# A change to a kernel

A Trainium2 kernel in Tile for eight cores. Each change is traced through the code before it is run; then its result is given, and at the end why.

## The inputs

From the reference program:

~~~python
D_MODEL = 1024
BATCH = 1
SEQ = 1024
DEPTH = 1
HEAD_DIM = 64
BLOCK = 128
A_Q_HEADS = 6
A_KV_HEADS = 2
WINDOW = 128
A_WIDTH = A_Q_HEADS * HEAD_DIM
A_KV_WIDTH = A_KV_HEADS * HEAD_DIM
B_HEADS = 4
B_WIDTH = B_HEADS * HEAD_DIM
DECAY_RANK = 64
ICLR_RANK = 64
GATE_RANK = 128
GN_EPS = 64e-5
C_HEADS = 6
C_WIDTH = C_HEADS * HEAD_DIM
MIX_WIDTH = A_WIDTH + B_WIDTH + C_WIDTH
A_COLS = A_WIDTH + 2 * A_KV_WIDTH
B_COLS = 3 * B_WIDTH + DECAY_RANK + ICLR_RANK + GATE_RANK
C_COLS = 3 * C_WIDTH
IN_COLS = A_COLS + B_COLS + C_COLS
NUM_BUCKETS = 32
MAX_EXACT = NUM_BUCKETS // 2
MAX_DISTANCE = 128
N_EXPERTS = 16
N_GROUPS = 4
EXPERTS_PER_GROUP = N_EXPERTS // N_GROUPS
TOP_K = 2
D_FF_EXPERT = 256
LN_EPS = 1e-5
ALPHA = (2 * DEPTH) ** 0.25
BETA_INIT = (8 * DEPTH) ** -0.25
kernel_name = "hybrid_swa_rwkv7_stickbreak_grouped_moe"
_drawn_inputs = setup_float32
def setup_float32(seed: int = 0) -> dict:
    key = jax.random.key(0)
    ks = iter(jax.random.split(key, 40))
    f32 = jnp.float32
    L = DEPTH
    nrm = lambda shape, s: jax.random.normal(next(ks), shape, f32) * s
    uni = lambda shape, lo, hi: jax.random.uniform(next(ks), shape, f32, lo, hi)
    return {
        "x": nrm((BATCH, SEQ, D_MODEL), 1.0),
        "ln0_g": 1.0 + nrm((D_MODEL,), 0.02),
        "ln0_b": nrm((D_MODEL,), 0.02),
        "w_in": nrm((L, D_MODEL, IN_COLS), D_MODEL ** -0.5),
        "w_out": nrm((L, MIX_WIDTH, D_MODEL), MIX_WIDTH ** -0.5 * BETA_INIT),
        "sinks": nrm((L, A_Q_HEADS), 0.5),
        "rel_bias": nrm((NUM_BUCKETS, A_Q_HEADS), 0.5),
        "shift_mu": uni((L, B_COLS), 0.0, 1.0),
        "decay_w0": uni((L, B_WIDTH), -6.0, -1.0),
        "decay_up": nrm((L, DECAY_RANK, B_WIDTH), 0.5 * DECAY_RANK ** -0.5),
        "iclr_a0": nrm((L, B_WIDTH), 0.1),
        "iclr_up": nrm((L, ICLR_RANK, B_WIDTH), ICLR_RANK ** -0.5),
        "gate_up": nrm((L, GATE_RANK, B_WIDTH), GATE_RANK ** -0.5),
        "k_k": 0.85 + nrm((L, B_WIDTH), 0.05),
        "k_a": 1.0 + nrm((L, B_WIDTH), 0.05),
        "r_k": nrm((L, B_HEADS, HEAD_DIM), 0.1),
        "lnx_g": 1.0 + nrm((L, B_WIDTH), 0.02),
        "lnx_b": nrm((L, B_WIDTH), 0.02),
        "ln1_g": 1.0 + nrm((L, D_MODEL), 0.02),
        "ln1_b": nrm((L, D_MODEL), 0.02),
        "router_w": nrm((D_MODEL, N_EXPERTS), D_MODEL ** -0.5),
        "router_bias": nrm((N_EXPERTS,), 0.01),
        "w_gate": nrm((L, N_EXPERTS, D_MODEL, D_FF_EXPERT), D_MODEL ** -0.5),
        "w_up": nrm((L, N_EXPERTS, D_MODEL, D_FF_EXPERT), D_MODEL ** -0.5),
        "w_down": nrm((L, N_EXPERTS, D_FF_EXPERT, D_MODEL), D_FF_EXPERT ** -0.5 * BETA_INIT),
        "ln2_g": 1.0 + nrm((L, D_MODEL), 0.02),
        "ln2_b": nrm((L, D_MODEL), 0.02),
    }
def setup_float32(seed=0):
    import zlib
    import numpy as np
    out = dict(_drawn_inputs(seed))
    spreads = {}
    factors = {'sinks': 8.0,
     'decay_up': 3.05,
     'iclr_a0': 2.899,
     'lnx_g': 4.725,
     'lnx_b': 4.782,
     'ln2_g': 2.802,
     'ln2_b': 2.803}
    for name, (base, spread) in spreads.items():
        noise = np.random.default_rng([zlib.crc32(name.encode()), seed]).standard_normal(out[name].shape)
        drawn = base * np.exp(spread * noise) if base else spread * noise
        out[name] = __import__('jax').numpy.asarray(drawn.astype(out[name].dtype))
    for name, factor in factors.items():
        out[name] = (out[name] * factor).astype(out[name].dtype)
    return out
def setup_inputs():
    return {k: jnp.asarray(v).astype(jnp.bfloat16) for k, v in setup_float32(0).items()}
~~~

## The kernel

This version passes the check below. Parts that the changes do not touch are left out, as marked.

~~~python
import math
import ml_dtypes
import numpy as np
import concourse.bass as bass
from concourse import mybir
F32 = mybir.dt.float32
BF = mybir.dt.bfloat16
F16 = mybir.dt.float16
FR = mybir.dt.float32r
AF = mybir.ActivationFunctionType
ALU = mybir.AluOpType
AX = mybir.AxisListType
GROUPS = [list(range(8))]
ALPHA = 2.0 ** 0.25
NEG = -30000.0
C0 = math.exp(-0.5)
CAP = 32
def input_shard_spec():
    e8 = ("core_a", "core_b", "hbm")
    return {
        "w_gate": (None, e8, None, None),
        "w_up": (None, e8, None, None),
        "w_down": (None, e8, None, None),
    }
def _bucket(dist):
    d = np.maximum(dist, 1).astype(np.float32)
    large = 16 + (np.log(d / np.float32(16)) / np.float32(math.log(8.0)) * np.float32(16)).astype(np.int32)
    large = np.minimum(large, 31)
    return np.where(dist < 16, dist, large)
def _consts():
# ... lines 31 to 33 left out
    ui = (p <= f).astype(np.float32)
    ident = np.eye(128, dtype=np.float32)
# ... lines 36 to 42 left out
    parts = {
# ... lines 44 to 49 left out
        "iota": np.tile(np.arange(1, 129, dtype=np.float32)[None, :], (128, 1)),
# ... lines 51 to 58 left out
    return np.concatenate(list(parts.values()), 1).astype(np.float16), off, oh[0:33].astype(np.float16)
def _percore():
    t = np.zeros((8, 128, 32), np.float32)
    for c in range(8):
        for kb in range(8):
            t[c, :, kb] = 0.0 if kb < c else NEG
        t[c, :, 8] = NEG if c == 0 else 0.0
        t[c, :, 9] = 0.0 if c == 0 else 1.0
        for i in range(1, 8):
            t[c, :, 10 + i] = 1.0 if i == c else 0.0
    return t.reshape(1024, 32)
def kernel(tc, ins, outs):
    nc = tc.nc
    V, S, G, T, SP = nc.vector, nc.scalar, nc.gpsimd, nc.tensor, nc.sync
# ... lines 73 to 82 left out
    skew_d = nc.dram_tensor("skew", [6, 384], F16)
    import contextlib
    es = contextlib.ExitStack()
    with es:
        cp = es.enter_context(tc.sbuf_pool(name="cp", bufs=1))
        wk = es.enter_context(tc.sbuf_pool(name="wk", bufs=2))
        psB = es.enter_context(tc.psum_pool(name="psB", bufs=2))
        psS = es.enter_context(tc.psum_pool(name="psS", bufs=3))
        psO = es.enter_context(tc.psum_pool(name="psO", bufs=1))
        p1 = tc.sbuf_pool(name="p1", bufs=1)
        cur = [p1.__enter__()]
        PERS = {"rwh", "csb", "wrA", "hO", "aI", "cb", "prm", "pc", "rw", "rbias", "wo", "wg", "wu", "wd", "g1b", "b1b", "g2b", "b2b",
# ... lines 95 to 97 left out
        TOP = {"x2", "xh", "wB", "spt", "ssum"}
        def sb(shape, dt, name):
            return (cp if name in PERS else xpool[0] if name in TOP else cur[0]).tile(shape, dt, name=name)
        def big():
            return psB.tile([128, 2, 512], F32, name="big")
        def sm(shape=(128, 512), dt=F32):
            return psS.tile(list(shape), dt, name="sm")
        def after(a, b):
            tc.add_manual_dep(a.ins, b.ins.name, mybir.DependencyInfo(mybir.DependencyClass.NoSync, mybir.DependencyReason.DATA), reason="issue order")
        pid = SP.partition_id()
        pidA = S.partition_id()
        x2 = sb([128, 2, 1024], BF, "x2")
        SP.dma_start(out=x2[:, 1, 0:512], in_=ins["x"][0, bass.ds(pid * 128, 128), 0:512])
        S.dma_start(out=x2[:, 1, 512:1024], in_=ins["x"][0, bass.ds(pidA * 128, 128), 512:1024])
        cb = sb([128, cb_np.shape[1]], F16, "cb")
        SP.dma_start(out=cb[:, 0:128], in_=cb_d[:, 0:128])
        prm = sb([32, 128], BF, "prm")
        prm2 = sb([18, 128], BF, "prm2")
        prow = {}
        r = 0
        def ldp(nm, n, q, tile, base):
            nonlocal r
            src = ins[nm]
            if nm == "r_k":
                src = src[0].rearrange("h d -> (h d)")
            elif len(src.shape) == 2:
                src = src[0]
            else:
                src = src[:]
            q.dma_start(out=tile[r - base:r - base + n, :], in_=src.rearrange("(n p) -> n p", p=128))
            prow[nm] = r
            r += n
# ... lines 130 to 133 left out
        pc = sb([128, 32], F32, "pc")
        def ldB(c_, q):
            q.dma_start(out=wB[:, :, c_ * 256:(c_ + 1) * 256], in_=wv[:, :, 640 + c_ * 256:640 + (c_ + 1) * 256])
        ldp("ln0_g", 8, S, prm, 0)
        ldp("ln0_b", 8, S, prm, 0)
        SP.dma_start(out=x2[:, 0], in_=ins["x"][0, bass.ds(((pid + 7) % 8) * 128, 128), :])
# ... lines 140 to 147 left out
        S.dma_start(out=rb[0:32, :], in_=ins["rel_bias"][:, :])
        S.dma_start(out=oh[:], in_=oh_d[:, :])
        ups = sb([128, 256], BF, "ups")
        SP.dma_start(out=ups[0:64], in_=ins["decay_up"][0])
        SP.dma_start(out=ups[64:128], in_=ins["iclr_up"][0])
        ldB(3, SP)
        SP.dma_start(out=pc[:], in_=pc_d[bass.ds(pid * 128, 128), :])
        ldB(1, SP)
        SP.dma_start(out=cb[:, 128:], in_=cb_d[:, 128:])
# ... lines 157 to 164 left out
        gup = sb([128, 256], BF, "gup")
        SP.dma_start(out=gup[:], in_=ins["gate_up"][0])
        wos = sb([128, 1024], BF, "wos")
        tri = sb([128, 256], F16, "tri")
        SP.dma_start(out=tri[:], in_=tri_d[:, :])
        for q in range(2):
            SP.dma_start(out=wA[:, :, q * 320:(q + 1) * 320], in_=wv[:, :, q * 320:(q + 1) * 320])
        def row_bc(ap, n, name, dt=BF):
            t = sb([128, n], dt, name)
            return t, SP.dma_start(out=t[:], in_=ap.partition_broadcast(128))
        snk, _ = row_bc(ins["sinks"][0], 6, "snk")
        lxg, _ = row_bc(ins["lnx_g"][0], 256, "lxg")
        lxb, _ = row_bc(ins["lnx_b"][0], 256, "lxb")
        rw = sb([128, 8, 16], BF, "rw")
        SP.dma_start(out=rw[:], in_=ins["router_w"].rearrange("(k p) n -> p k n", p=128))
        rbias, _ = row_bc(ins["router_bias"][:], 16, "rbias")
        late = {"kv": [], "mn": []}
        wo = sb([128, 8, 1024], BF, "wo")
        wg = sb([128, 8, 2, 256], BF, "wg")
        wu = sb([128, 8, 2, 256], BF, "wu")
        wd = sb([128, 2, 2, 1024], BF, "wd")
        def C(name, a=0, b=None):
            o, n = coff[name]
            return cb[:, o + a:o + (n if b is None else b)]
        ident = C("ident")
# ... lines 190 to 195 left out
        last = {}
        def rstd_of(var, n, eps, name):
            t = wk.tile([128, n], F32, name="rs_" + name)
            q = (G if name == "ln0" else V).tensor_scalar(t[:], var, eps, None, ALU.add)
            if name == "ln0" and "pow" in last:
                after(q, last["pow"])
            r_ = wk.tile([128, n], F32, name="rr_" + name)
            last["pow"] = G.tensor_tensor(r_[:], t[:], nhalf[:, 0:n], ALU.pow)
            return r_
        skt = sb([6, 384], F16, "skt")
        ps = sm()
        T.matmul(ps[0:6, 0:384], lhsT=rb[0:33, :], rhs=oh[:], start=True, stop=True)
        S.activation(skt[:], ps[0:6, 0:384], AF.Copy)
        SP.dma_start(out=skew_d[:, :], in_=skt[:])
        Bm = sb([128, 6, 256], F16, "Bm")
        flat = skew_d[:, :].rearrange("h f -> (h f)")
        SP.dma_start(out=Bm[:], in_=bass.AP(flat.tensor, 0, [[1, 128], [384, 6], [1, 256]]))
# ... lines 213 to 225 left out
        par = sb([128, 50], F32, "par")
        identb = sb([128, 128], BF, "identb")
        G.tensor_copy(identb[:], ident)
        pps = psS.tile([128, 32], BF, name="sm")
        T.transpose(pps[:], prm[:], identb[0:32, 0:32])
        S.activation(par[:, 0:32], pps[:], AF.Copy)
        def P(nm, i, n=1):
            return par[:, prow[nm] + i:prow[nm] + i + n]
        hO = sb([128, 8, 129], F16, "hO")
        hP = sb([128, 8, 128], F16, "hP")
        tpo = [psS.tile([128, 4, 128], F16, name="sm") for q in range(2)]
# ... lines 237 to 248 left out
        tpp = psS.tile([128, 8, 128], F16, name="sm")
# ... lines 250 to 275 left out
        sxg = sb([128, 128], F16, "sxg")
# ... lines 277 to 280 left out
        for mm in (6, 7, 2, 3, 0, 1, 4, 5):
# ... lines 282 to 284 left out
            tmp = wk.tile([128, 128], F32, name="shtmp")
# ... lines 286 to 310 left out
        pw_cm.__exit__(None, None, None)
        x_cm = tc.sbuf_pool(name="x", bufs=1, reuse_waits="tile")
        xpool[0] = x_cm.__enter__()
        lb = sb([128, 2, 4], F32, "lb")
# ... lines 315 to 319 left out
        for mm in range(2):
            S.activation(Em[:, mm], Lx[:, mm], AF.Exp, scale=C0 / 2, bias=lb[:, mm, 0:1])
        for mm in range(2):
# ... lines 323 to 326 left out
        for mm in range(2):
# ... lines 328 to 334 left out
        for mm in range(2):
            T.matmul(nps[:, mm * 128:(mm + 1) * 128], lhsT=nbc[:, 2 * mm:2 * mm + 2].rearrange("p a b -> p (a b)"), rhs=idr[:], start=True, stop=True)
        kp = sb([128, 2, 128], F32, "kp")
        for mm in range(2):
# ... lines 339 to 343 left out
        lK = sb([128, 2, 128], FR, "lK")
        lB = sb([128, 2, 128], FR, "lB")
        rA = sb([128, 2, 256], FR, "rA")
        V.scalar_tensor_tensor(aE[:], sg[:, 2:4], 1.0, Em[:, :, 1:129], ALU.add, ALU.mult)
        for mm in range(2):
            V.scalar_tensor_tensor(u1[:, mm], pB[:, 2 + mm], par2[:, 10 + mm:11 + mm], aE[:, mm], ALU.mult, ALU.mult)
        for mm in range(2):
# ... lines 351 to 355 left out
        D1 = sb([128, 2, 64], FR, "D1")
        D2 = sb([128, 2, 64], FR, "D2")
        dW = sb([128, 2, 64], F16, "dW")
        for mm in range(2):
# ... lines 360 to 362 left out
        vt = sb([128, 256], F16, "vt")
        tp = psS.tile([128, 256], F16, name="sm")
        for mm in range(2):
            T.transpose(tp[:, mm * 128:(mm + 1) * 128], vT[:, mm], ident)
        S.activation(vt[:], tp[:], AF.Copy)
        hp = lambda h: (h // 2, slice(64 * (h % 2), 64 * (h % 2) + 64))
        hc = lambda h: slice(h * 64, (h + 1) * 64)
        HG = ((0, 2), (1, 3))
        Pt = [None, None]
        msu_sl = cb[:, coff["su"][0]:coff["su"][0] + 256].rearrange("p (x b) -> p x b", x=2).unsqueeze(2).broadcast_to([128, 2, 2, 128])
        for g in range(2):
# ... lines 374 to 378 left out
            Pt[g] = wk.tile([128, 4, 128], F16, name="P%d" % g)
# ... lines 380 to 389 left out
        for g in range(2):
            zz_[g] = psO.tile([128, 512], F32, name="acc") if g else sm()
# ... lines 392 to 394 left out
            for j, h in enumerate(HG[g]):
                T.matmul(zz_[g][:, j * 128 + 64:j * 128 + 128], lhsT=Gk[:, h], rhs=vt[:, hc(h)], start=False, stop=False, skip_group_check=True)
        def evict(g, o, i):
            if g:
                S.activation(o, i, AF.Copy)
            else:
                V.tensor_copy(o, i)
        for lev in range(7):
            for g in range(2):
                pcur = Pt[g]
                zb = wk.tile([128, 2, 128], F16, name="zb%d" % g)
# ... lines 406 to 415 left out
                if lev < 6:
                    Pt[g] = wk.tile([128, 4, 128], F16, name="P%d" % g)
                    w_ = 512 if lev < 5 else 256
                    evict(g, Pt[g][:].rearrange("p a b -> p (a b)")[:, 0:w_], pn[:, 0:w_])
        pq = sb([128, 4, 128], F16, "pq")
        for g in range(2):
            evict(g, pq[:, g::2], zz_[g][:, 0:256].rearrange("p (a b) -> p a b", a=2))
        TB = sb([128, 4, 2, 64], F16, "TB")
# ... lines 424 to 430 left out
        ps = sm()
# ... lines 432 to 440 left out
        mnA = sb([64, 8, 512], F16, "mnA")
        with tc.collective(replica_groups=GROUPS, shared_outs=[mnA[:]], sems=1) as cc:
            (rv,) = cc.sems
            late["mn"].append(cc.remote_dma_broadcast_einops(mnA[:], mn[:].rearrange("p a b -> p (a b)"), remote_sem=rv, repeat="R p f -> S p R f"))
            cc.wait_inc(rv, 16, acquire=[mnA[:]])
        qcB = sb([128, 3, 2, 128], F16, "qcB")
        G.memset(qcB[:], 0.0)
        kv = sb([128, 2, 384], F16, "kv")
        ps = big()
        for mm in range(3):
# ... lines 451 to 459 left out
        ps = big()
        for mm in range(3):
# ... lines 462 to 467 left out
        with tc.collective(replica_groups=GROUPS, shared_outs=[kvA[:]], sems=1, stream="kv") as cc:
            (rv,) = cc.sems
            late["kv"].append(cc.remote_dma_broadcast_einops(kvA[:], kv[:].rearrange("p a b -> p (a b)"), remote_sem=rv, repeat="R p f -> S p R f"))
            cc.wait_inc(rv, 16, acquire=[kvA[:]])
        qaT = sb([128, 3, 128], F16, "qaT")
        kaT = sb([128, 256], F16, "kaT")
        va = sb([128, 2, 128], F16, "va")
        V.tensor_scalar(Bm[:, :, 0:128], Bm[:, :, 0:128], pc[:, 8:9], None, ALU.add)
        ps = big()
# ... lines 477 to 480 left out
        for mm in range(3):
# ... lines 482 to 486 left out
        ps = big()
        for b in range(2):
            for i in range(8):
                T.matmul(ps[:, 0, b * 128:(b + 1) * 128], lhsT=(hO[:, i, 1:129] if b else hP[:, i]), rhs=wA[:, i, 512:640], start=(i == 0), stop=(i == 7))
        S.activation(va[:].rearrange("p a b -> p (a b)"), ps[:, 0, 0:256], AF.Copy)
        spt = sb([128, 8, 768], F16, "spt")
        ssum = sb([128, 8, 768], F16, "ssum")
        def zmm(dst, j):
            for p_ in range(3):
                lt = kv[:, 0, p_ * 128:(p_ + 1) * 128] if j == 0 else kvA[:, 7 - j, p_ * 128:(p_ + 1) * 128]
                T.matmul(dst[:, p_ // 2, (p_ % 2) * 256:(p_ % 2) * 256 + 256], lhsT=lt, rhs=qcB[:, p_].rearrange("p a b -> p (a b)"), start=(p_ != 1), stop=False, skip_group_check=True)
            if j == 0:
                for o, n in ((0, 4), (1, 2)):
                    T.matmul(dst[:, o, 0:n * 128].rearrange("p (a b) -> p a b", a=n), lhsT=ident, rhs=C("negtri").unsqueeze(1).broadcast_to([128, n, 128]), start=False, stop=False, skip_group_check=True)
        flat6 = lambda t: t[:].rearrange("p a b -> p (a b)")[:, 0:768]
        v2 = lambda ap: ap.rearrange("p (o f) -> p o f", o=2)
        for j in range(8):
            zz = big()
            zmm(zz, j)
            bias = 0.0 if j == 0 else pc[:, 7 - j:8 - j]
            lastsp = S.activation(spt[:, j], flat6(zz), AF.Softplus, bias=bias)
            if j == 1:
                V.tensor_copy(ssum[:, 1], spt[:, 0])
            elif j > 1:
                V.tensor_tensor(ssum[:, j], ssum[:, j - 1], spt[:, j - 1], ALU.add)
        mixT = sb([128, 8, 128], F16, "mixT")
        mx = sb([128, 6], F32, "mx")
        nmx = sb([128, 6], F32, "nmx")
        den = sb([128, 6], F32, "den")
        esk = sb([128, 6], F32, "esk")
        pp = sb([128, 6, 256], F16, "pp")
        for hh in ((0, 1), (2,)):
            n = len(hh)
            lgs = [sm() for g in range(2)]
            for g in range(2):
                for j, h in enumerate(hh):
                    T.matmul(lgs[g][:, j * 256:(j + 1) * 256], lhsT=C("flip"), rhs=Bm[:, 3 * g + h], start=(j == 0), stop=False, skip_group_check=True)
            for j, h in enumerate(hh):
                for g in range(2):
                    bs = 64 * g
                    T.matmul(lgs[g][:, j * 256:(j + 1) * 256], lhsT=qaT[bs:bs + 64, h], rhs=kaT[bs:bs + 64, :], start=False, stop=True, skip_group_check=True)
            for g in range(2):
                lg = lgs[g]
                gs = slice(3 * g + hh[0], 3 * g + hh[0] + n)
                V.tensor_reduce(mx[:, gs], lg[:, 0:n * 256].rearrange("p (a b) -> p a b", a=n), AX.X, ALU.max)
                V.tensor_tensor(mx[:, gs], mx[:, gs], snk[:, gs], ALU.max)
                V.tensor_scalar(nmx[:, gs], mx[:, gs], -1.0, None, ALU.mult)
                V.tensor_tensor(esk[:, gs], snk[:, gs], mx[:, gs], ALU.subtract)
                after(S.activation(esk[:, gs], esk[:, gs], AF.Exp), lastsp)
                for j, h_ in enumerate(hh):
                    h = 3 * g + h_
                    after(S.activation(pp[:, h], lg[:, j * 256:(j + 1) * 256], AF.Exp, bias=nmx[:, h:h + 1], accum_out=den[:, h:h + 1]), lastsp)
        V.tensor_tensor(den[:], den[:], esk[:], ALU.add)
        V.reciprocal(den[:], den[:])
        for h in range(6):
            V.tensor_scalar(pp[:, h], pp[:, h], den[:, h:h + 1], None, ALU.mult)
        pT = sb([128, 6, 2, 128], F16, "pT")
        for half in range(2):
            tp = psS.tile([128, 3, 2, 128], F16, name="sm")
            for mm in range(3):
                for b in range(2):
                    T.transpose(tp[:, mm, b], pp[:, half * 3 + mm, b * 128:(b + 1) * 128], ident)
            V.tensor_copy(pT[:, half * 3:half * 3 + 3], tp[:])
        aps = sm()
        for h in range(6):
            g = h // 3
            bs = 64 * (h % 2)
            for b in range(2):
                T.matmul(aps[bs:bs + 64, (h // 2) * 128:(h // 2 + 1) * 128], lhsT=va[:, b, g * 64:(g + 1) * 64], rhs=pT[:, h, b], start=(b == 0), stop=(b == 1), skip_group_check=True)
        V.tensor_copy(mixT[:, 0:3].rearrange("p a b -> p (a b)"), aps[:, 0:384])
        SP.dma_start(out=wos[:], in_=ins["w_out"][0, bass.ds(pid * 128, 128), :])
        pps = psS.tile([128, 18], BF, name="sm")
        T.transpose(pps[:], prm2[:], identb[0:18, 0:18])
        V.tensor_copy(par[:, 32:50], pps[:])
        rwx = sb([128, 3, 8, 16], F32, "rwx")
        rwh = sb([128, 3, 2, 8, 16], F16, "rwh")
        G.tensor_tensor(rwx[:, 0], rw[:], P("ln1_g", 0, 8).unsqueeze(2).broadcast_to([128, 8, 16]), ALU.mult)
        G.tensor_scalar(rwx[:, 1], rwx[:, 0], ALPHA, None, ALU.mult)
        G.tensor_tensor(rwx[:, 2], rw[:], P("ln1_b", 0, 8).unsqueeze(2).broadcast_to([128, 8, 16]), ALU.mult)
        for j in range(3):
            G.tensor_copy(rwh[:, j, 0], rwx[:, j])
            G.tensor_tensor(rwx[:, j], rwx[:, j], rwh[:, j, 0], ALU.subtract)
            G.tensor_copy(rwh[:, j, 1], rwx[:, j])
        woT = sb([128, 8, 128], BF, "woT")
        tp = psS.tile([128, 8, 128], BF, name="sm")
        for i in range(8):
            T.transpose(tp[:, i], wos[:, i * 128:(i + 1) * 128], identb[:])
        V.tensor_copy(woT[:], tp[:])
        rps = sm()
        for i in range(8):
            for hl_ in range(2):
                T.matmul(rps[:, 0:16], lhsT=woT[:, i], rhs=rwh[:, 0, hl_, i], start=(i == 0 and hl_ == 0), stop=(i == 7 and hl_ == 1), skip_group_check=True)
        for q, j in ((1, 0), (2, 2)):
            for i in range(8):
                for hl_ in range(2):
                    T.matmul(rps[:, q * 16:q * 16 + 16], lhsT=C("ones"), rhs=rwh[:, j, hl_, i], start=False, stop=(i == 7 and hl_ == 1), skip_group_check=True)
        csb = sb([128, 2, 16], F32, "csb")
        wrf = sb([128, 16], F32, "wrf")
        wrh = sb([128, 2, 16], F16, "wrh")
        V.tensor_copy(csb[:].rearrange("p a b -> p (a b)"), rps[:, 16:48])
        V.tensor_copy(wrf[:], rps[:, 0:16])
        G.tensor_copy(wrh[:, 0], wrf[:])
        G.tensor_tensor(wrf[:], wrf[:], wrh[:, 0], ALU.subtract)
        G.tensor_copy(wrh[:, 1], wrf[:])
        wrA = sb([128, 8, 32], F16, "wrA")
        with tc.collective(replica_groups=GROUPS, shared_outs=[wrA[:]], sems=1, stream="wr") as cc:
            (rv,) = cc.sems
            cc.remote_dma_broadcast_einops(wrA[:], wrh[:].rearrange("p a b -> p (a b)"), remote_sem=rv, repeat="R p f -> S p R f")
            cc.wait_inc(rv, 16, acquire=[wrA[:]])
        Grk = sb([128, 4, 2, 128], F16, "Grk")
# ... lines 597 to 602 left out
            V.tensor_tensor(Grk[:, g::2].rearrange("p a c d -> p a c d"), ps[:].rearrange("p (a c b) -> p a c b", a=2, c=2), C("ui").unsqueeze(1).unsqueeze(1).broadcast_to([128, 2, 2, 128]), ALU.mult)
        hT = sb([64, 4, 128], F16, "hT")
        hp2 = [sm(), sm()]
# ... lines 606 to 612 left out
        gps = sm()
        T.matmul(gps[:, 0:256], lhsT=sxg[:], rhs=gup[:], start=True, stop=True)
        gt = sb([128, 256], F32, "gt")
        V.tensor_copy(gt[:], gps[:, 0:256])
        rk = sb([128, 2, 128], F16, "rk")
        for mm in range(2):
            V.scalar_tensor_tensor(rk[:, mm], rA[:, mm, 128:256], P("r_k", mm), lK[:, mm], ALU.mult, ALU.mult)
        bns = sm()
        for mm in range(2):
            T.matmul(bns[:, 2 * mm:2 * mm + 2], lhsT=rk[:, mm], rhs=C("hind"), start=True, stop=True)
        bsum = sb([128, 4], F32, "bsum")
        V.tensor_copy(bsum[:], bns[:, 0:4])
        bon = sb([128, 256], F32, "bon")
# ... lines 626 to 629 left out
        Sc = wk.tile([64, 4, 64], F16, name="Sc")
        mv8 = mnA[:].rearrange("p r (h f) -> p r h f", h=4)
        V.tensor_copy(Sc[:], mv8[:, 0, :, 64:128])
        S0 = sb([64, 4, 64], F32, "S0")
        V.tensor_scalar(S0[:], Sc[:], pc[0:64, 11:12], None, ALU.mult)
        for i in range(1, 7):
            ps = sm()
# ... lines 637 to 639 left out
            Sn = wk.tile([64, 4, 64], F16, name="Sc")
            V.tensor_tensor(Sn[:], psv, mv8[:, i, :, 64:128], ALU.add)
            V.scalar_tensor_tensor(S0[:], Sn[:], pc[0:64, 11 + i:12 + i], S0[:], ALU.mult, ALU.add)
            Sc = Sn
        S0b = sb([64, 4, 64], F16, "S0b")
# ... lines 645 to 665 left out
        tp = psS.tile([128, 2, 128], F16, name="sm")
        for mm in range(2):
# ... lines 668 to 673 left out
        ld.append(SP.dma_start(out=wo[:], in_=ins["w_out"][0].rearrange("(k p) n -> p k n", p=128)))
        ld.append(SP.dma_start(out=g1b[:], in_=ins["ln1_g"][0].partition_broadcast(128)))
        ld.append(SP.dma_start(out=b1b[:], in_=ins["ln1_b"][0].partition_broadcast(128)))
# ... lines 677 to 681 left out
        ld.append(SP.dma_start(out=g2b[:], in_=ins["ln2_g"][0].partition_broadcast(128)))
        ld.append(SP.dma_start(out=b2b[:], in_=ins["ln2_b"][0].partition_broadcast(128)))
        ops_ = psO.tile([128, 512], F32, name="acc")
        for j in range(8):
            zz = big()
            zmm(zz, j)
            for o, n in ((0, 512), (1, 256)):
# ... lines 689 to 693 left out
            w = wk.tile([128, 768], F16, name="wC_")
            S.activation(w[:], flat6(zz), AF.Exp, bias=bias)
            for h in range(6):
                p_, o = h // 2, h % 2
                vv = kv[:, 1, h * 64:(h + 1) * 64] if j == 0 else kvA[:, 7 - j, 384 + h * 64:384 + (h + 1) * 64]
                T.matmul(ops_[o * 64:(o + 1) * 64, p_ * 128:(p_ + 1) * 128], lhsT=vv, rhs=w[:, h * 128:(h + 1) * 128], start=(j == 0 and p_ == 0), stop=(j == 7), skip_group_check=True)
        V.tensor_copy(mixT[:, 5:8].rearrange("p a b -> p (a b)"), ops_[:, 0:384])
        x_cm.__exit__(None, None, None)
        p1.__exit__(None, None, None)
        cur[0] = es.enter_context(tc.sbuf_pool(name="p2", bufs=1, reuse_waits="tile"))
        mp = [sm(), sm()]
        for n in range(2):
            for kk in range(4):
                i = 4 * n + kk
                for hl_ in range(2):
                    T.matmul(mp[n][:, kk * 128:(kk + 1) * 128], lhsT=hO[:, i, 1:129], rhs=aI[:, hl_], start=(kk == 0 and hl_ == 0), stop=False, skip_group_check=True)
            for i in (3, 4, 0, 1, 2):
                T.matmul(mp[n][:], lhsT=mixT[:, i], rhs=wo[:, i, n * 512:(n + 1) * 512], start=False, stop=False, skip_group_check=True)
        lps = sm()
        for i in range(8):
            for hl_ in range(2):
                T.matmul(lps[:, 0:16], lhsT=hO[:, i, 1:129], rhs=rwh[:, 1, hl_, i], start=(i == 0 and hl_ == 0), stop=False, skip_group_check=True)
        for i in (3, 4, 0, 1, 2, 5, 6, 7):
            for hl_ in range(2):
                T.matmul(lps[:, 0:16], lhsT=mixT[:, i], rhs=wrA[:, i, hl_ * 16:hl_ * 16 + 16], start=False, stop=(i == 7 and hl_ == 1), skip_group_check=True)
        for n in range(2):
            for i in (5, 6, 7):
                T.matmul(mp[n][:], lhsT=mixT[:, i], rhs=wo[:, i, n * 512:(n + 1) * 512], start=False, stop=(i == 7), skip_group_check=True)
# ... lines 722 to 731 left out
        nmr1 = wk.tile([128, 1], F32, name="nmr")
# ... lines 733 to 750 left out
        gs = sb([128, 4], F32, "gs")
# ... lines 752 to 789 left out
        gate_v = gates[:].rearrange("p (r e) -> p r e", e=2)
        def place(e, rnd):
            io = C("iota", rnd * 32, rnd * 32 + 32).unsqueeze(1).broadcast_to([128, 8, 32])
            V.tensor_tensor(Pd[:, e], io, pose_v[:, :, e].unsqueeze(2).broadcast_to([128, 8, 32]), ALU.is_equal)
        def dispatch(e):
            for q in range(4):
                ps = sm()
# ... lines 797 to 805 left out
            with tc.collective(replica_groups=GROUPS, shared_outs=[xr[e][:]], sems=1) as cc:
                (rv,) = cc.sems
                cc.remote_dma_broadcast_einops(xr[e][:], xs[e][:], remote_sem=rv, rearrange="R p S f -> S p R f")
                cc.wait_inc(rv, 16, acquire=[xr[e][:]])
        def gate_mats():
            for e in range(2):
                V.tensor_tensor(Pg[:, e].rearrange("p t r c -> p r t c"), Pd[:, e].rearrange("p r (t c) -> p r t c", t=2), gate_v[:, :, e].unsqueeze(2).unsqueeze(3).broadcast_to([128, 8, 2, 16]), ALU.mult)
            tp = psS.tile([128, 4, 128], F16, name="sm")
            for a_ in range(4):
                T.transpose(tp[:, a_], Pg[:, a_ // 2, a_ % 2].rearrange("p r c -> p (r c)"), ident)
            V.tensor_copy(PgT[:].rearrange("p a b f -> p (a b f)"), tp[:].rearrange("p a f -> p (a f)"))
        def up(e):
            pg = big()
            for ff in range(2):
                for gu, w_ in ((0, wg), (1, wu)):
                    for i in range(8):
                        T.matmul(pg[:, ff, gu * 256:(gu + 1) * 256].rearrange("p (r c) -> p r c", r=8), lhsT=w_[:, i, e, ff * 128:(ff + 1) * 128],
                                 rhs=xr[e][:, :, i * 32:i * 32 + 32], start=(i == 0), stop=(i == 7))
            S.activation(sl_[:], pg[:, :, 0:256], AF.Silu)
            for ff in range(2):
                V.tensor_tensor(act[:, e, ff].rearrange("p t r c -> p r t c"), sl_[:, ff].rearrange("p (r t c) -> p r t c", r=8, t=2),
                                pg[:, ff, 256:512].rearrange("p (r t c) -> p r t c", r=8, t=2), ALU.mult)
        def down(e):
            for t_ in range(2):
                for n2 in range(2):
# ... lines 831 to 837 left out
            with tc.collective(replica_groups=GROUPS, shared_outs=[yb[e][:]], sems=1) as cc:
                (rv,) = cc.sems
                cc.remote_dma_broadcast_einops(yb[e][:].rearrange("p a f -> p (a f)"), yy[e][:].rearrange("p a f -> p (a f)"), remote_sem=rv, rearrange="R (S c) f -> S (R c) f")
                cc.wait_inc(rv, 16, acquire=[yb[e][:]])
        for e in range(2):
            place(e, 0)
# ... lines 844 to 856 left out
        fp = big()
        def combine():
            for n in range(2):
                for hl_ in range(2):
                    T.matmul(fp[:, n], lhsT=aI[:, hl_], rhs=h1t[:, n * 512:(n + 1) * 512], start=(hl_ == 0), stop=False)
            for e in range(2):
                for n in range(2):
                    for t_ in range(2):
                        T.matmul(fp[:, n], lhsT=PgT[:, e, t_], rhs=yb[e][:, t_, n * 512:(n + 1) * 512], start=False, stop=(e == 1 and t_ == 1))
# ... lines 866 to 904 left out
        with tc.collective(replica_groups=GROUPS, shared_outs=[oA[:]], sems=1) as cc:
            (rv,) = cc.sems
            cc.remote_dma_broadcast_einops(oA[:], ob[:], remote_sem=rv, repeat="R p f -> S p R f")
            cc.wait_inc(rv, 16, acquire=[oA[:]])
        SP.dma_start(out=out[0].rearrange("(r p) f -> p r f", p=128), in_=oA[:])
~~~

## The check

Each version is built for the chip and then run in the instruction-level simulator with its race detector on. The run must end, and the outputs must be finite and agree with the reference within bounds. A version can fail by a data race, a semaphore race, a deadlock, NaN or inf, wrong values, a read of memory that it has not written, or a refusal by the build. The simulator fills memory that was never written with NaN and refuses most reads of bytes that still belong to an earlier tile. Tile gives a tile its slot at its first write; tiles of one tag take their slots in the order in which the code first writes them, while other ready work may be reordered; a deadlock over slots is found when the kernel is built. The race detector takes semaphore waits and drains, with what follows from them, as order. Queue order serves between TensorE's matmuls and transposes, except in the row-tile case below; on another engine it does not order a compute instruction's write after an earlier compute instruction's read, whatever the distance. It also counts as data races, when nothing orders them, two engines on one PSUM bank and 32-partition quadrant, reads included; two matmuls from different row tiles of one tiling mode into one bank and quadrant; and two Pool instructions in which different Q7 cores both read or both write the same 16 partitions, the cores being counted from each operand's start partition. A wait on an engine's compute instruction covers its earlier compute instructions. Most reads of SBUF or PSUM bytes last written under another tensor's name are refused, padding included.

## Change 1, to the kernel above

~~~diff
--- before.py
+++ after.py
@@ -489,6 +489,40 @@
             for i in range(8):
                 T.matmul(ps[:, 0, b * 128:(b + 1) * 128], lhsT=(hO[:, i, 1:129] if b else hP[:, i]), rhs=wA[:, i, 512:640], start=(i == 0), stop=(i == 7))
         S.activation(va[:].rearrange("p a b -> p (a b)"), ps[:, 0, 0:256], AF.Copy)
+        Grk = sb([128, 4, 2, 128], F16, "Grk")
+        for g in range(2):
+            ps = sm()
+            for j, h in enumerate(HG[g]):
+                mm, bs = hp(h)
+                T.matmul(ps[:, j * 256:j * 256 + 128], lhsT=lK[bs, mm], rhs=rA[bs, mm, 128:256], start=True, stop=True)
+                T.matmul(ps[:, j * 256 + 128:j * 256 + 256], lhsT=lB[bs, mm], rhs=rA[bs, mm, 128:256], start=True, stop=True)
+            V.tensor_tensor(Grk[:, g::2].rearrange("p a c d -> p a c d"), ps[:].rearrange("p (a c b) -> p a c b", a=2, c=2), C("ui").unsqueeze(1).unsqueeze(1).broadcast_to([128, 2, 2, 128]), ALU.mult)
+        hT = sb([64, 4, 128], F16, "hT")
+        hp2 = [sm(), sm()]
+        for g in range(2):
+            for j, h in enumerate(HG[g]):
+                mm, bs = hp(h)
+                T.matmul(hp2[g][0:64, j * 128:(j + 1) * 128], lhsT=D1[bs, mm], rhs=rA[bs, mm, 128:256], start=(j == 0), stop=False, skip_group_check=True)
+            for j, h in enumerate(HG[g]):
+                T.matmul(hp2[g][0:64, j * 128:(j + 1) * 128], lhsT=pq[:, h, 0:64], rhs=Grk[:, h, 1], start=False, stop=True, skip_group_check=True)
+            V.tensor_copy(hT[:, g::2], hp2[g][0:64, 0:256].rearrange("p (a b) -> p a b", a=2))
+        gps = sm()
+        T.matmul(gps[:, 0:256], lhsT=sxg[:], rhs=gup[:], start=True, stop=True)
+        gt = sb([128, 256], F32, "gt")
+        V.tensor_copy(gt[:], gps[:, 0:256])
+        rk = sb([128, 2, 128], F16, "rk")
+        for mm in range(2):
+            V.scalar_tensor_tensor(rk[:, mm], rA[:, mm, 128:256], P("r_k", mm), lK[:, mm], ALU.mult, ALU.mult)
+        bns = sm()
+        for mm in range(2):
+            T.matmul(bns[:, 2 * mm:2 * mm + 2], lhsT=rk[:, mm], rhs=C("hind"), start=True, stop=True)
+        bsum = sb([128, 4], F32, "bsum")
+        V.tensor_copy(bsum[:], bns[:, 0:4])
+        bon = sb([128, 256], F32, "bon")
+        for h in range(4):
+            V.scalar_tensor_tensor(bon[:, hc(h)], vt[:, hc(h)], bsum[:, h:h + 1], lxb[:, hc(h)], ALU.mult, ALU.add)
+        G.tensor_tensor(bon[:], bon[:], gt[:], ALU.mult)
+        G.tensor_tensor(gt[:], gt[:], lxg[:], ALU.mult)
         spt = sb([128, 8, 768], F16, "spt")
         ssum = sb([128, 8, 768], F16, "ssum")
         def zmm(dst, j):
@@ -500,16 +534,37 @@
                     T.matmul(dst[:, o, 0:n * 128].rearrange("p (a b) -> p a b", a=n), lhsT=ident, rhs=C("negtri").unsqueeze(1).broadcast_to([128, n, 128]), start=False, stop=False, skip_group_check=True)
         flat6 = lambda t: t[:].rearrange("p a b -> p (a b)")[:, 0:768]
         v2 = lambda ap: ap.rearrange("p (o f) -> p o f", o=2)
-        for j in range(8):
+        def phase1(j):
             zz = big()
             zmm(zz, j)
             bias = 0.0 if j == 0 else pc[:, 7 - j:8 - j]
-            lastsp = S.activation(spt[:, j], flat6(zz), AF.Softplus, bias=bias)
+            last['sp'] = S.activation(spt[:, j], flat6(zz), AF.Softplus, bias=bias)
             if j == 1:
                 V.tensor_copy(ssum[:, 1], spt[:, 0])
             elif j > 1:
                 V.tensor_tensor(ssum[:, j], ssum[:, j - 1], spt[:, j - 1], ALU.add)
+        Sc = wk.tile([64, 4, 64], F16, name="Sc")
+        mv8 = mnA[:].rearrange("p r (h f) -> p r h f", h=4)
+        V.tensor_copy(Sc[:], mv8[:, 0, :, 64:128])
+        S0 = sb([64, 4, 64], F32, "S0")
+        V.tensor_scalar(S0[:], Sc[:], pc[0:64, 11:12], None, ALU.mult)
+        Scs = [Sc]
+        def chain(i):
+            Sc = Scs[-1]
+            ps = sm()
+            psv = ps[0:64, 0:256].rearrange("p (a b) -> p a b", a=4)
+            for h in range(4):
+                T.matmul(ps[0:64, hc(h)], lhsT=mv8[:, i, h, 0:64], rhs=Sc[:, h], start=True, stop=True)
+            Sn = wk.tile([64, 4, 64], F16, name="Sc")
+            V.tensor_tensor(Sn[:], psv, mv8[:, i, :, 64:128], ALU.add)
+            V.scalar_tensor_tensor(S0[:], Sn[:], pc[0:64, 11 + i:12 + i], S0[:], ALU.mult, ALU.add)
+            Scs.append(Sn)
         mixT = sb([128, 8, 128], F16, "mixT")
+        SP.dma_start(out=wos[:], in_=ins["w_out"][0, bass.ds(pid * 128, 128), :])
+        for j in range(8):
+            phase1(j)
+            if 1 <= j <= 6:
+                chain(j)
         mx = sb([128, 6], F32, "mx")
         nmx = sb([128, 6], F32, "nmx")
         den = sb([128, 6], F32, "den")
@@ -532,115 +587,14 @@
                 V.tensor_tensor(mx[:, gs], mx[:, gs], snk[:, gs], ALU.max)
                 V.tensor_scalar(nmx[:, gs], mx[:, gs], -1.0, None, ALU.mult)
                 V.tensor_tensor(esk[:, gs], snk[:, gs], mx[:, gs], ALU.subtract)
-                after(S.activation(esk[:, gs], esk[:, gs], AF.Exp), lastsp)
+                after(S.activation(esk[:, gs], esk[:, gs], AF.Exp), last['sp'])
                 for j, h_ in enumerate(hh):
                     h = 3 * g + h_
-                    after(S.activation(pp[:, h], lg[:, j * 256:(j + 1) * 256], AF.Exp, bias=nmx[:, h:h + 1], accum_out=den[:, h:h + 1]), lastsp)
+                    after(S.activation(pp[:, h], lg[:, j * 256:(j + 1) * 256], AF.Exp, bias=nmx[:, h:h + 1], accum_out=den[:, h:h + 1]), last['sp'])
         V.tensor_tensor(den[:], den[:], esk[:], ALU.add)
         V.reciprocal(den[:], den[:])
         for h in range(6):
             V.tensor_scalar(pp[:, h], pp[:, h], den[:, h:h + 1], None, ALU.mult)
-        pT = sb([128, 6, 2, 128], F16, "pT")
-        for half in range(2):
-            tp = psS.tile([128, 3, 2, 128], F16, name="sm")
-            for mm in range(3):
-                for b in range(2):
-                    T.transpose(tp[:, mm, b], pp[:, half * 3 + mm, b * 128:(b + 1) * 128], ident)
-            V.tensor_copy(pT[:, half * 3:half * 3 + 3], tp[:])
-        aps = sm()
-        for h in range(6):
-            g = h // 3
-            bs = 64 * (h % 2)
-            for b in range(2):
-                T.matmul(aps[bs:bs + 64, (h // 2) * 128:(h // 2 + 1) * 128], lhsT=va[:, b, g * 64:(g + 1) * 64], rhs=pT[:, h, b], start=(b == 0), stop=(b == 1), skip_group_check=True)
-        V.tensor_copy(mixT[:, 0:3].rearrange("p a b -> p (a b)"), aps[:, 0:384])
-        SP.dma_start(out=wos[:], in_=ins["w_out"][0, bass.ds(pid * 128, 128), :])
-        pps = psS.tile([128, 18], BF, name="sm")
-        T.transpose(pps[:], prm2[:], identb[0:18, 0:18])
-        V.tensor_copy(par[:, 32:50], pps[:])
-        rwx = sb([128, 3, 8, 16], F32, "rwx")
-        rwh = sb([128, 3, 2, 8, 16], F16, "rwh")
-        G.tensor_tensor(rwx[:, 0], rw[:], P("ln1_g", 0, 8).unsqueeze(2).broadcast_to([128, 8, 16]), ALU.mult)
-        G.tensor_scalar(rwx[:, 1], rwx[:, 0], ALPHA, None, ALU.mult)
-        G.tensor_tensor(rwx[:, 2], rw[:], P("ln1_b", 0, 8).unsqueeze(2).broadcast_to([128, 8, 16]), ALU.mult)
-        for j in range(3):
-            G.tensor_copy(rwh[:, j, 0], rwx[:, j])
-            G.tensor_tensor(rwx[:, j], rwx[:, j], rwh[:, j, 0], ALU.subtract)
-            G.tensor_copy(rwh[:, j, 1], rwx[:, j])
-        woT = sb([128, 8, 128], BF, "woT")
-        tp = psS.tile([128, 8, 128], BF, name="sm")
-        for i in range(8):
-            T.transpose(tp[:, i], wos[:, i * 128:(i + 1) * 128], identb[:])
-        V.tensor_copy(woT[:], tp[:])
-        rps = sm()
-        for i in range(8):
-            for hl_ in range(2):
-                T.matmul(rps[:, 0:16], lhsT=woT[:, i], rhs=rwh[:, 0, hl_, i], start=(i == 0 and hl_ == 0), stop=(i == 7 and hl_ == 1), skip_group_check=True)
-        for q, j in ((1, 0), (2, 2)):
-            for i in range(8):
-                for hl_ in range(2):
-                    T.matmul(rps[:, q * 16:q * 16 + 16], lhsT=C("ones"), rhs=rwh[:, j, hl_, i], start=False, stop=(i == 7 and hl_ == 1), skip_group_check=True)
-        csb = sb([128, 2, 16], F32, "csb")
-        wrf = sb([128, 16], F32, "wrf")
-        wrh = sb([128, 2, 16], F16, "wrh")
-        V.tensor_copy(csb[:].rearrange("p a b -> p (a b)"), rps[:, 16:48])
-        V.tensor_copy(wrf[:], rps[:, 0:16])
-        G.tensor_copy(wrh[:, 0], wrf[:])
-        G.tensor_tensor(wrf[:], wrf[:], wrh[:, 0], ALU.subtract)
-        G.tensor_copy(wrh[:, 1], wrf[:])
-        wrA = sb([128, 8, 32], F16, "wrA")
-        with tc.collective(replica_groups=GROUPS, shared_outs=[wrA[:]], sems=1, stream="wr") as cc:
-            (rv,) = cc.sems
-            cc.remote_dma_broadcast_einops(wrA[:], wrh[:].rearrange("p a b -> p (a b)"), remote_sem=rv, repeat="R p f -> S p R f")
-            cc.wait_inc(rv, 16, acquire=[wrA[:]])
-        Grk = sb([128, 4, 2, 128], F16, "Grk")
-        for g in range(2):
-            ps = sm()
-            for j, h in enumerate(HG[g]):
-                mm, bs = hp(h)
-                T.matmul(ps[:, j * 256:j * 256 + 128], lhsT=lK[bs, mm], rhs=rA[bs, mm, 128:256], start=True, stop=True)
-                T.matmul(ps[:, j * 256 + 128:j * 256 + 256], lhsT=lB[bs, mm], rhs=rA[bs, mm, 128:256], start=True, stop=True)
-            V.tensor_tensor(Grk[:, g::2].rearrange("p a c d -> p a c d"), ps[:].rearrange("p (a c b) -> p a c b", a=2, c=2), C("ui").unsqueeze(1).unsqueeze(1).broadcast_to([128, 2, 2, 128]), ALU.mult)
-        hT = sb([64, 4, 128], F16, "hT")
-        hp2 = [sm(), sm()]
-        for g in range(2):
-            for j, h in enumerate(HG[g]):
-                mm, bs = hp(h)
-                T.matmul(hp2[g][0:64, j * 128:(j + 1) * 128], lhsT=D1[bs, mm], rhs=rA[bs, mm, 128:256], start=(j == 0), stop=False, skip_group_check=True)
-            for j, h in enumerate(HG[g]):
-                T.matmul(hp2[g][0:64, j * 128:(j + 1) * 128], lhsT=pq[:, h, 0:64], rhs=Grk[:, h, 1], start=False, stop=True, skip_group_check=True)
-            V.tensor_copy(hT[:, g::2], hp2[g][0:64, 0:256].rearrange("p (a b) -> p a b", a=2))
-        gps = sm()
-        T.matmul(gps[:, 0:256], lhsT=sxg[:], rhs=gup[:], start=True, stop=True)
-        gt = sb([128, 256], F32, "gt")
-        V.tensor_copy(gt[:], gps[:, 0:256])
-        rk = sb([128, 2, 128], F16, "rk")
-        for mm in range(2):
-            V.scalar_tensor_tensor(rk[:, mm], rA[:, mm, 128:256], P("r_k", mm), lK[:, mm], ALU.mult, ALU.mult)
-        bns = sm()
-        for mm in range(2):
-            T.matmul(bns[:, 2 * mm:2 * mm + 2], lhsT=rk[:, mm], rhs=C("hind"), start=True, stop=True)
-        bsum = sb([128, 4], F32, "bsum")
-        V.tensor_copy(bsum[:], bns[:, 0:4])
-        bon = sb([128, 256], F32, "bon")
-        for h in range(4):
-            V.scalar_tensor_tensor(bon[:, hc(h)], vt[:, hc(h)], bsum[:, h:h + 1], lxb[:, hc(h)], ALU.mult, ALU.add)
-        G.tensor_tensor(bon[:], bon[:], gt[:], ALU.mult)
-        G.tensor_tensor(gt[:], gt[:], lxg[:], ALU.mult)
-        Sc = wk.tile([64, 4, 64], F16, name="Sc")
-        mv8 = mnA[:].rearrange("p r (h f) -> p r h f", h=4)
-        V.tensor_copy(Sc[:], mv8[:, 0, :, 64:128])
-        S0 = sb([64, 4, 64], F32, "S0")
-        V.tensor_scalar(S0[:], Sc[:], pc[0:64, 11:12], None, ALU.mult)
-        for i in range(1, 7):
-            ps = sm()
-            psv = ps[0:64, 0:256].rearrange("p (a b) -> p a b", a=4)
-            for h in range(4):
-                T.matmul(ps[0:64, hc(h)], lhsT=mv8[:, i, h, 0:64], rhs=Sc[:, h], start=True, stop=True)
-            Sn = wk.tile([64, 4, 64], F16, name="Sc")
-            V.tensor_tensor(Sn[:], psv, mv8[:, i, :, 64:128], ALU.add)
-            V.scalar_tensor_tensor(S0[:], Sn[:], pc[0:64, 11 + i:12 + i], S0[:], ALU.mult, ALU.add)
-            Sc = Sn
         S0b = sb([64, 4, 64], F16, "S0b")
         V.tensor_copy(S0b[:], S0[:])
         yps = sm()
@@ -682,7 +636,7 @@
         ld.append(SP.dma_start(out=g2b[:], in_=ins["ln2_g"][0].partition_broadcast(128)))
         ld.append(SP.dma_start(out=b2b[:], in_=ins["ln2_b"][0].partition_broadcast(128)))
         ops_ = psO.tile([128, 512], F32, name="acc")
-        for j in range(8):
+        def phase2(j):
             zz = big()
             zmm(zz, j)
             for o, n in ((0, 512), (1, 256)):
@@ -697,28 +651,93 @@
                 p_, o = h // 2, h % 2
                 vv = kv[:, 1, h * 64:(h + 1) * 64] if j == 0 else kvA[:, 7 - j, 384 + h * 64:384 + (h + 1) * 64]
                 T.matmul(ops_[o * 64:(o + 1) * 64, p_ * 128:(p_ + 1) * 128], lhsT=vv, rhs=w[:, h * 128:(h + 1) * 128], start=(j == 0 and p_ == 0), stop=(j == 7), skip_group_check=True)
-        V.tensor_copy(mixT[:, 5:8].rearrange("p a b -> p (a b)"), ops_[:, 0:384])
-        x_cm.__exit__(None, None, None)
-        p1.__exit__(None, None, None)
-        cur[0] = es.enter_context(tc.sbuf_pool(name="p2", bufs=1, reuse_waits="tile"))
+        phase2(0)
+        phase2(1)
+        pT = sb([128, 6, 2, 128], F16, "pT")
+        for half in range(2):
+            tp = psS.tile([128, 3, 2, 128], F16, name="sm")
+            for mm in range(3):
+                for b in range(2):
+                    T.transpose(tp[:, mm, b], pp[:, half * 3 + mm, b * 128:(b + 1) * 128], ident)
+            V.tensor_copy(pT[:, half * 3:half * 3 + 3], tp[:])
+        aps = sm()
+        for h in range(6):
+            g = h // 3
+            bs = 64 * (h % 2)
+            for b in range(2):
+                T.matmul(aps[bs:bs + 64, (h // 2) * 128:(h // 2 + 1) * 128], lhsT=va[:, b, g * 64:(g + 1) * 64], rhs=pT[:, h, b], start=(b == 0), stop=(b == 1), skip_group_check=True)
+        V.tensor_copy(mixT[:, 0:3].rearrange("p a b -> p (a b)"), aps[:, 0:384])
+        pps = psS.tile([128, 18], BF, name="sm")
+        T.transpose(pps[:], prm2[:], identb[0:18, 0:18])
+        V.tensor_copy(par[:, 32:50], pps[:])
+        rwx = sb([128, 3, 8, 16], F32, "rwx")
+        rwh = sb([128, 3, 8, 2, 16], F16, "rwh")
+        G.tensor_tensor(rwx[:, 0], rw[:], P("ln1_g", 0, 8).unsqueeze(2).broadcast_to([128, 8, 16]), ALU.mult)
+        G.tensor_scalar(rwx[:, 1], rwx[:, 0], ALPHA, None, ALU.mult)
+        G.tensor_tensor(rwx[:, 2], rw[:], P("ln1_b", 0, 8).unsqueeze(2).broadcast_to([128, 8, 16]), ALU.mult)
+        for j in range(3):
+            G.tensor_copy(rwh[:, j, :, 0], rwx[:, j])
+            G.tensor_tensor(rwx[:, j], rwx[:, j], rwh[:, j, :, 0], ALU.subtract)
+            G.tensor_copy(rwh[:, j, :, 1], rwx[:, j])
+        woT = sb([128, 8, 128], BF, "woT")
+        tp = psS.tile([128, 8, 128], BF, name="sm")
+        for i in range(8):
+            T.transpose(tp[:, i], wos[:, i * 128:(i + 1) * 128], identb[:])
+        V.tensor_copy(woT[:], tp[:])
+        rps = sm()
+        for i in range(8):
+            T.matmul(rps[:, 0:32], lhsT=woT[:, i], rhs=rwh[:, 0, i].rearrange("p a b -> p (a b)"), start=(i == 0), stop=(i == 7), skip_group_check=True)
+        for q, j in ((1, 0), (2, 2)):
+            for i in range(8):
+                T.matmul(rps[:, q * 32:q * 32 + 32], lhsT=C("ones"), rhs=rwh[:, j, i].rearrange("p a b -> p (a b)"), start=False, stop=(i == 7), skip_group_check=True)
+        csb = sb([128, 2, 16], F32, "csb")
+        wrf = sb([128, 16], F32, "wrf")
+        wrh = sb([128, 2, 16], F16, "wrh")
+        rpc = sb([128, 3, 2, 16], F32, "rpc")
+        V.tensor_copy(rpc[:].rearrange("p a c b -> p (a c b)"), rps[:, 0:96])
+        G.tensor_tensor(csb[:], rpc[:, 1:3, 0], rpc[:, 1:3, 1], ALU.add)
+        G.tensor_tensor(wrf[:], rpc[:, 0, 0], rpc[:, 0, 1], ALU.add)
+        G.tensor_copy(wrh[:, 0], wrf[:])
+        G.tensor_tensor(wrf[:], wrf[:], wrh[:, 0], ALU.subtract)
+        G.tensor_copy(wrh[:, 1], wrf[:])
+        wrA = sb([128, 8, 32], F16, "wrA")
+        with tc.collective(replica_groups=GROUPS, shared_outs=[wrA[:]], sems=1, stream="wr") as cc:
+            (rv,) = cc.sems
+            cc.remote_dma_broadcast_einops(wrA[:], wrh[:].rearrange("p a b -> p (a b)"), remote_sem=rv, repeat="R p f -> S p R f")
+            cc.wait_inc(rv, 16, acquire=[wrA[:]])
+        for j in range(2, 4):
+            phase2(j)
         mp = [sm(), sm()]
+        lps = ops_[:, 384:416]
         for n in range(2):
             for kk in range(4):
                 i = 4 * n + kk
                 for hl_ in range(2):
                     T.matmul(mp[n][:, kk * 128:(kk + 1) * 128], lhsT=hO[:, i, 1:129], rhs=aI[:, hl_], start=(kk == 0 and hl_ == 0), stop=False, skip_group_check=True)
-            for i in (3, 4, 0, 1, 2):
-                T.matmul(mp[n][:], lhsT=mixT[:, i], rhs=wo[:, i, n * 512:(n + 1) * 512], start=False, stop=False, skip_group_check=True)
-        lps = sm()
         for i in range(8):
-            for hl_ in range(2):
-                T.matmul(lps[:, 0:16], lhsT=hO[:, i, 1:129], rhs=rwh[:, 1, hl_, i], start=(i == 0 and hl_ == 0), stop=False, skip_group_check=True)
-        for i in (3, 4, 0, 1, 2, 5, 6, 7):
-            for hl_ in range(2):
-                T.matmul(lps[:, 0:16], lhsT=mixT[:, i], rhs=wrA[:, i, hl_ * 16:hl_ * 16 + 16], start=False, stop=(i == 7 and hl_ == 1), skip_group_check=True)
-        for n in range(2):
-            for i in (5, 6, 7):
-                T.matmul(mp[n][:], lhsT=mixT[:, i], rhs=wo[:, i, n * 512:(n + 1) * 512], start=False, stop=(i == 7), skip_group_check=True)
+            T.matmul(lps, lhsT=hO[:, i, 1:129], rhs=rwh[:, 1, i].rearrange("p a b -> p (a b)"), start=False, stop=False, skip_group_check=True)
+        def wout(ii, n_):
+            for n in n_:
+                for i in ii:
+                    T.matmul(mp[n][:], lhsT=mixT[:, i], rhs=wo[:, i, n * 512:(n + 1) * 512], start=False, stop=(i == 7), skip_group_check=True)
+        def lg_(ii):
+            for i in ii:
+                T.matmul(lps, lhsT=mixT[:, i], rhs=wrA[:, i], start=False, stop=(i == 7), skip_group_check=True)
+        for j in range(4, 6):
+            phase2(j)
+        wout((0, 1, 2, 3, 4), (0, 1))
+        lg_((0, 1, 2, 3, 4))
+        for j in range(6, 8):
+            phase2(j)
+        V.tensor_copy(mixT[:, 5:8].rearrange("p a b -> p (a b)"), ops_[:, 0:384])
+        x_cm.__exit__(None, None, None)
+        p1.__exit__(None, None, None)
+        cur[0] = es.enter_context(tc.sbuf_pool(name="p2", bufs=1, reuse_waits="tile"))
+        lg_((5, 6, 7))
+        wout((5, 6, 7), (0, 1))
+        lsum = sb([128, 16], F32, "lsum")
+        V.tensor_copy(lsum[:], lps[:, 0:16])
+        V.tensor_tensor(lsum[:], lps[:, 16:32], lsum[:], ALU.add)
         st1 = sb([128, 2, 6], F32, "st1")
         mv1 = sb([128, 2], F32, "mv1")
         for n in range(2):
~~~

### Trace

1. The diff, hunk by hunk.
- Hunk 1 moves the blocks for `Grk`, `hT`, `gps`/`gt`, `rk`, `bns`, `bon` to just after `va`. They use tag `sm` (psS, 3 slots) and read lK, lB, D1, rA, pq, sxg, gup, vt, lxb, lxg and `P("r_k", mm)`.
- Hunk 2 turns the Softplus loop into `phase1(j)` and the state recurrence into `chain(i)`. It interleaves the two (tags `big`, `sm`, `Sc`), and `lastsp` becomes `last['sp']`. The `wos` load moves up.
- Hunk 3 removes the `pT`, `pps`, `rwx`, `woT`, `rps`, `wrA`, `Grk` and recurrence blocks from their old places.
- Hunk 4 turns the second loop into `phase2(j)`.
- Hunk 5 puts `pT`, `aps`, `pps`→`par[:, 32:50]`, `rwh` (now [128,3,8,2,16]), `rps` (96 columns), new `rpc`, and `wrA` after `phase2(1)`. `lps` becomes `ops_[:, 384:416]`, the matmuls into `mp` are spread over the phases, and `lsum` is new.

2. `last['sp']` and the closures. `last` is the dict that also holds "pow", a different key. The seventh and last overwrite of 'sp' is made at j=7, before the `after(...)` calls, so they name the same Softplus as before. Closed.

3. `chain`. j=1..6 calls chain(1)..chain(6), and pc columns 12..17 match the old `range(1, 7)`. Tag `Sc` has two slots. The initial Sc takes slot 0 and chain(1)'s Sn slot 1. Chain(2)'s Sn needs slot 0, whose readers are the `S0` scale and chain(1)'s four matmuls, all earlier. Chain(6) repeats the pattern. Can it block? It waits on mnA, which every core sends before this point without depending on wr. Closed.

4. `sm` rotation. In hunk 1 the order is Grk g=0, Grk g=1, hp2[0], hp2[1], gps, bns. hp2[1] is the fourth and takes the slot freed by the Grk g=0 product, which needs no hp2. gps is fifth and waits only for the Grk g=1 product. In hunk 5 `mp` takes two slots after `rps` has been read by the `rpc` copy, and no `sm` tile is written before the printed end of the `mp` sums. Closed.

5. `lps` inside the bank of `ops_`. Could a `first_mm` wipe the logits, or could stale bits add garbage? `start=(j == 0 and p_ == 0)` holds for h=0 (partitions 0-63) and h=1 (64-127) in `phase2(0)`. By the Trainium skill (PSUM page), each such start clears the bits of the whole 2 KiB bank on its quadrants. Columns 384:416 are therefore clear on all four quadrants. The first lps matmul (i=0, start=False) overwrites, and the later ones add. phase2(2..7) has no start. All these operands contract over 128 partitions, so there are no different row tiles. The order between the starts and the first lps matmul is TensorE queue order in code order, and rwh is produced well after `phase2(0)`. The VectorE read of `ops_[:, 0:384]` precedes `lg_((5, 6, 7))`, which needs its output mixT[:, 5:8]. Closed by `start=(j == 0 and p_ == 0)`.

6. The layouts of `rwh`, `rps`, `rpc`. `rwh[:, j, :, 0]` is the high half and `[:, j, :, 1]` the low. `rwh[:, 0, i]` flattens to 32 columns, high then low. rps 0:32 carries q=0, 32:64 q=1, 64:96 q=2. Only i=0 of the first group starts, so the others overwrite first. `rpc` is [128,3,2,16] = 96 columns, which matches. The GpSimd adds read `rpc` in SBUF, not PSUM, so they are legal. wrA[:, i] holds 32 columns in the same high/low order. Closed.

7. `lsum`. The copy reads PSUM into SBUF, and the add takes one PSUM input and one SBUF input, which is legal on VectorE. No reader of it is printed. If an unprinted unchanged line still reads `lps[:, 0:16]`, only the low fp16 part of the weights would be lost; this cannot be decided from the printed lines.

8. The moved reads: who writes the bytes first? `lxb`, `lxg`, `gup`, `sxg`, `vt`, `pq`, D1, lK, lB and rA are all written earlier in the code. That leaves `P("r_k", mm)` in
`V.scalar_tensor_tensor(rk[:, mm], rA[:, mm, 128:256], P("r_k", mm), lK[:, mm], ...)`.
P returns `par[:, prow[nm] + i:prow[nm] + i + n]`. `par` is [128,50]. Columns 0:32 are written early by `S.activation(par[:, 0:32], pps[:], AF.Copy)` from `prm`. Columns 32:50 are written only by `V.tensor_copy(par[:, 32:50], pps[:])` from `prm2`.

9. On which side of column 32 does r_k lie? The assigning calls are partly left out, but the sizes settle it. In rows of 128, ln0_g 8 and ln0_b 8 give 16, and the two calls are printed with `prm`, base 0. shift_mu has B_COLS = 768+64+64+128 = 1024, so 8 rows, for 24. decay_w0, iclr_a0, k_k and k_a have 256 each, 2 rows, for 32. That fills prm exactly. The remaining vectors read through `P` are ln1_g 8, ln1_b 8 and r_k 4×64 = 256, so 2 rows: 18, the height of `prm2 = sb([18, 128], ...)`. The shift, decay, rate and key vectors feed the recurrence long before the passing code's `pps` transpose of prm2, so they cannot be in prm2. r_k is therefore within columns 32..49.

10. Order before and after. In the passing code the `par[:, 32:50]` copy stands ahead of the `rk` loop. After the change `rk` follows `va`, ahead of phase1, while the copy stands after `phase2(1)`. Does Tile repair it? Tile derives dependencies from the order in which the code accesses a tile. Here the read comes first, so the later copy is ordered behind the read as a write after read. No other printed write covers 32:50. Thus both trips, mm=0 and mm=1, read columns of `par` that nothing has written. `par` has its slot from the 0:32 write, so nothing at build time needs to object.

11. Consequence. The pointer scalar comes from never-written bytes, which the simulator fills with NaN, or which would still be an earlier tile's if the slot was reused. Let through, NaN would go to rk, bns, bsum, bon and the output. `P("ln1_g", 0, 8)` and `P("ln1_b", 0, 8)` remain after the copy and are sound.

12. Space: rpc adds 384 bytes and lsum 64 per partition; the total cannot be formed. The `wos` load ahead of the loop writes a tile of its own, and its transposes follow it. The wr collective now stands in the code after phase2(1), which needs kvA, and every core sends kv earlier. No cycle appears.

13. Weighing. The read of `par` columns for r_k ahead of their only write is certain on every schedule and comes well before the outputs. The unseen reader of the logits is only possible and later. The forecast is a refusal of a read of unwritten memory at `rk`, with NaN as the same fault's other face.

Verdict before the run: it reads memory that it has not written, or goes out of bounds (chance of passing: 4 in 100).

### Result

The version read memory that it had not written, or went out of bounds.

~~~text
concourse.bass_interp.WorkerFailure: Worker process crashed during simulation: 1 (exit code 1), 2 (exit code 1), 3 (exit code 1), 4 (exit code 1), 5 (exit code 1), 6 (exit code 1), 7 (exit code 1), 8 (exit code 1)
Worker 1 raised RuntimeError: Attempt to read data for sbuf tensor par_211 (id: 41) accessed memory that's uninitialized
(The other workers' errors are in this exception's `raised`, and on stderr.)
~~~

## Trying a fix

Steps 8 to 10 found this fault: the message names `par_211`, the `par` whose columns 32:50 the `rk` loop reads ahead of their only write. A repair writes them first, keeping the moved block. Separately, step 7's open point: the unchanged reader of the logits likely still names `lps`.

~~~diff
--- before.py
+++ after.py
@@ -511,4 +511,7 @@
         gt = sb([128, 256], F32, "gt")
         V.tensor_copy(gt[:], gps[:, 0:256])
+        pps = psS.tile([128, 18], BF, name="sm")
+        T.transpose(pps[:], prm2[:], identb[0:18, 0:18])
+        V.tensor_copy(par[:, 32:50], pps[:])
         rk = sb([128, 2, 128], F16, "rk")
         for mm in range(2):
@@ -668,7 +671,4 @@
                 T.matmul(aps[bs:bs + 64, (h // 2) * 128:(h // 2 + 1) * 128], lhsT=va[:, b, g * 64:(g + 1) * 64], rhs=pT[:, h, b], start=(b == 0), stop=(b == 1), skip_group_check=True)
         V.tensor_copy(mixT[:, 0:3].rearrange("p a b -> p (a b)"), aps[:, 0:384])
-        pps = psS.tile([128, 18], BF, name="sm")
-        T.transpose(pps[:], prm2[:], identb[0:18, 0:18])
-        V.tensor_copy(par[:, 32:50], pps[:])
         rwx = sb([128, 3, 8, 16], F32, "rwx")
         rwh = sb([128, 3, 8, 2, 16], F16, "rwh")
@@ -739,4 +739,5 @@
         V.tensor_copy(lsum[:], lps[:, 0:16])
         V.tensor_tensor(lsum[:], lps[:, 16:32], lsum[:], ALU.add)
+        lps = lsum
         st1 = sb([128, 2, 6], F32, "st1")
         mv1 = sb([128, 2], F32, "mv1")
~~~

The copy into `par[:, 32:50]` now precedes `P("r_k", mm)`, so Tile orders the read after it. `pps` follows `gps` in tag `sm` and takes the slot of `hp2[0]`, already read into `hT`; no space is added. Rebinding `lps` to `lsum` gives any later reader of 16 columns the full sum and is harmless otherwise. The remaining risk is a fault that the first one hid, in unseen lines, in space or in the shared bank. Chance of passing: 80 in 100.

The patched version passed the check.

The run confirms that writing `par[:, 32:50]` ahead of `rk` cures the fault; the patched version was not run on a chip. It keeps every move of the change except that of the `pps` block; besides the order needed, its extra `sm` tile only shifts the slots of that tag, so that `bns` now takes the slot of `hp2[1]`. `lps = lsum` rests on a guess at left-out lines and was not tested alone. The "columns 32:50" of the cause are too many: the `rk` loop reads two of them.

## Why change 1 failed

Tile's dependencies follow the order in which the code makes the accesses, so a read placed before its only write is not delayed; the later write is merely held behind it. Before the change, the copy into `par[:, 32:50]` stood ahead of the `rk` loop and protected it.

A chip would be harmed too (not run): `rk` would multiply by whatever bytes lay there, and `bns`, `bsum` and `bon` would carry them on.

The trace in hindsight. Steps 8 to 10 decided it.

Step 4 says that `mp` takes its slots after `rps` has been read by the `rpc` copy, but nothing makes it wait for that read: `rps` and the two tiles of `mp` fill the three slots of `sm` together, so `mp` waits only for the readers of older tiles. Its closing stands.

The row assignment in step 9 rested partly on the left-out `ldp` calls; the message and the patched version bear it out. The doubt in step 7 about an unprinted reader of `lps` stays open, since the patched version passes with `lps` rebound to `lsum` and so does not show which name that reader uses. Its pass supports the closings in steps 4, 5 and 6.

To carry over. When a block is moved earlier, trace each operand reached through a helper such as `P` to the write of the exact columns it returns; a tile filled in two parts may have only one part written by then.
